# A change to a kernel

A Trainium2 kernel in Tile. Each change is traced through the code before it is run; then its result is given, and at the end why.

## The inputs

From the reference program:

~~~python
D_MODEL = 1024
BATCH = 1
SEQ = 512
DEPTH = 1
ROPE_THETA = 500000.0
NORM_EPS = 1e-6
MLA_HEADS = 8
MLA_NOPE = 64
MLA_ROPE = 32
MLA_V = 64
KV_LORA = 4 * MLA_V
Q_LORA = 3 * KV_LORA
ATTN_Q_BLOCK = 128
MOBA_HEADS = 8
MOBA_HD = 64
MOBA_ROT = MOBA_HD // 4
MOBA_BLOCK = 256
MOBA_TOPK = 3
MOBA_Q_CHUNK = 32
N_GROUPS = 4
EXPERTS_PER_GROUP = 8
N_EXPERTS = N_GROUPS * EXPERTS_PER_GROUP
EXPERT_TOPK = 2
EXPERT_FF = 256
EXPERT_BLOCK = 256
IN_SPLITS = (Q_LORA, KV_LORA, MLA_ROPE,
             MOBA_HEADS * MOBA_HD, MOBA_HEADS * MOBA_HD, MOBA_HEADS * MOBA_HD,
             D_MODEL, D_MODEL)
IN_WIDTH = sum(IN_SPLITS)
kernel_name = 'hybrid_mla_moba_hmoe_block'
_drawn_inputs = setup_inputs
def setup_inputs(seed: int = 0) -> dict:
    key = jax.random.key(seed)
    ks = jax.random.split(key, 20)
    f32 = jnp.float32
    L = DEPTH
    def dense(k, shape, fan_in):
        return jax.random.normal(k, shape, f32) * fan_in ** -0.5
    def gain(k, shape):
        return 1.0 + 0.02 * jax.random.normal(k, shape, f32)
    return {
        'x': jax.random.normal(ks[0], (BATCH, SEQ, D_MODEL), f32),
        'attn_norm': gain(ks[1], (L, D_MODEL)),
        'w_in': dense(ks[2], (L, D_MODEL, IN_WIDTH), D_MODEL),
        'q_norm': gain(ks[3], (L, Q_LORA)),
        'w_uq': dense(ks[4], (L, Q_LORA, MLA_HEADS * (MLA_NOPE + MLA_ROPE)), Q_LORA),
        'kv_norm': gain(ks[5], (L, KV_LORA)),
        'w_ukv': dense(ks[6], (L, KV_LORA, MLA_HEADS * (MLA_NOPE + MLA_V)), KV_LORA),
        'w_o_mla': dense(ks[7], (L, MLA_HEADS * MLA_V, D_MODEL), MLA_HEADS * MLA_V),
        'w_o_moba': dense(ks[8], (L, MOBA_HEADS * MOBA_HD, D_MODEL), MOBA_HEADS * MOBA_HD),
        'w_out': dense(ks[9], (L, D_MODEL, D_MODEL), D_MODEL),
        'ffn_norm': gain(ks[10], (L, D_MODEL)),
        'w_router_group': dense(ks[11], (L, D_MODEL, N_GROUPS), D_MODEL),
        'b_router_group': 0.01 * jax.random.normal(ks[12], (L, N_GROUPS), f32),
        'w_router_expert': dense(ks[13], (L, N_GROUPS, D_MODEL, EXPERTS_PER_GROUP), D_MODEL),
        'b_router_expert': 0.01 * jax.random.normal(ks[14], (L, N_GROUPS, EXPERTS_PER_GROUP), f32),
        'w_exp_gate': dense(ks[15], (L, N_EXPERTS, D_MODEL, EXPERT_FF), D_MODEL),
        'w_exp_up': dense(ks[16], (L, N_EXPERTS, D_MODEL, EXPERT_FF), D_MODEL),
        'w_exp_down': dense(ks[17], (L, N_EXPERTS, EXPERT_FF, D_MODEL), EXPERT_FF),
        'final_norm': gain(ks[18], (D_MODEL,)),
    }
def setup_inputs(seed=0):
    import zlib
    import numpy as np
    out = dict(_drawn_inputs(seed))
    spreads = {}
    factors = {'attn_norm': 4.088,
     'q_norm': 5.575,
     'kv_norm': 8.0,
     'b_router_group': 27.408,
     'b_router_expert': 29.28,
     'final_norm': 8.433,
     'ffn_norm': 8.0}
    for name, (base, spread) in spreads.items():
        noise = np.random.default_rng([zlib.crc32(name.encode()), seed]).standard_normal(out[name].shape)
        drawn = base * np.exp(spread * noise) if base else spread * noise
        out[name] = jnp.asarray(drawn.astype(out[name].dtype))
    for name, factor in factors.items():
        out[name] = (out[name] * factor).astype(out[name].dtype)
    return out
~~~

## The kernel

This version passes the check below. Parts that the changes do not touch are left out, as marked.

~~~python
import math
from contextlib import ExitStack
import numpy as np
import concourse.bass as bass
import concourse.tile as tile
from concourse import mybir
from concourse.masks import make_identity
F32 = mybir.dt.float32
F32R = mybir.dt.float32r
BF16 = mybir.dt.bfloat16
F16 = mybir.dt.float16
I32 = mybir.dt.int32
U32 = mybir.dt.uint32
AF = mybir.ActivationFunctionType
ALU = mybir.AluOpType
AX = mybir.AxisListType
PSUM = bass.MemoryType.PSUM
P = 128
T = 512
NT = T // P
D = 1024
KD = D // P
QL, KVL, KR = 768, 256, 32
CC = QL + KVL + KR
H = 8
EPS = 1e-6
NEG = -1e30
NE = 32
NH = 18
class Layer:
    def __init__(self, ctx, tc, io):
        self.ctx, self.tc, self.nc, self.io = ctx, tc, tc.nc, io
    def evac_split(self, hi, lo, ps):
        nc = self.nc
        nc.scalar.copy(hi, ps)
        nc.vector.tensor_tensor(lo, ps, hi.bitcast(F32), ALU.subtract)
    def rstd(self, ss, n):
        nc = self.nc
        r = self.small.tile([P, 1], F32, name="rstd", tag="rstd", bufs=4)
        nc.gpsimd.tensor_scalar(r, ss, 1.0 / n, EPS, ALU.mult, ALU.add)
        nc.gpsimd.tensor_tensor(r, r, self.mhalf, ALU.pow)
        return r
    def load_split(self, src, shape, gain=None):
        nc = self.nc
        n = int(np.prod(shape))
        raw = self.wp.tile([P, n], F32, name="wraw", tag="wraw")
        hi = self.wp.tile([P, n], F32R, name="whi", tag="whi")
        lo = self.wp.tile([P, n], F32R, name="wlo", tag="wlo")
        rv, hv, lv = (w.rearrange("p (a b) -> p a b", a=shape[0]) for w in (raw, hi, lo))
        nc.sync.dma_start(rv, src)
        if gain is None:
            nc.scalar.copy(hi, raw)
            nc.vector.tensor_tensor(lo, raw, hi.bitcast(F32), ALU.subtract)
        else:
            for k in range(shape[0]):
                g = gain[:, k:k + 1]
                nc.scalar.mul(hv[:, k], rv[:, k], g)
                nc.vector.scalar_tensor_tensor(lv[:, k], rv[:, k], g, hv[:, k].bitcast(F32), ALU.mult, ALU.subtract)
        return hv, lv
    def half(self, name, dt=F32, shape=(2048,)):
        return self.big.tile([P] + list(shape), dt, name=name, tag="big")
    def ktiles(self, name, dt=F32, n=2):
        hs = [self.half(name, dt, (4, T)) for _ in range(n)]
        return hs
    def proj(self, w, groups, act_hi, act_lo, ncols, evac, gain):
        nc = self.nc
        ps = [self.acc.tile([P, 512], F32, name="pacc", tag="acc") for _ in range(NT)]
        ktot = sum(groups)
        k0 = 0
        for nk in groups:
            if self.first_w:
                hi, lo = self.first_w.pop(0)
            else:
                hi, lo = self.load_split(w(k0, nk), (nk, ncols), gain[:, k0:k0 + nk])
            for t in range(NT):
                ts = slice(t * P, (t + 1) * P)
                for k in range(nk):
                    kk = k0 + k
                    nc.tensor.matmul(ps[t][:, :ncols], act_hi[kk // 4][:, kk % 4, ts], hi[:, k], start=kk == 0, stop=False)
                    nc.tensor.matmul(ps[t][:, :ncols], act_hi[kk // 4][:, kk % 4, ts], lo[:, k], start=False, stop=False)
                    nc.tensor.matmul(ps[t][:, :ncols], act_lo[kk // 4][:, kk % 4, ts], hi[:, k], start=False, stop=kk == ktot - 1)
                if kk == ktot - 1:
                    evac(t, ps[t])
            k0 += nk
    def rope(self, dst, src, cc, ss, nh, half, f):
        nc = self.nc
        r = 2 * half
        t1 = self.rw.tile([P, nh, r], F32, name="rope1", tag="rope1", bufs=1)
        t2 = self.rw.tile([P, nh, r], F32, name="rope2", tag="rope2", bufs=1)
        def mul(o, a, b):
            nc.vector.scalar_tensor_tensor(o, a, f, b.unsqueeze(1).to_broadcast([P, nh, b.shape[1]]),
                                           ALU.mult, ALU.mult)
        mul(t1, src, cc)
        mul(t2[:, :, 0:half], src[:, :, half:r], ss[:, 0:half])
        mul(t2[:, :, half:r], src[:, :, 0:half], ss[:, half:r])
        nc.vector.tensor_tensor(dst, t1, t2, ALU.add)
    def setup(self):
        nc, tc, ctx, io = self.nc, self.tc, self.ctx, self.io
        self.const = ctx.enter_context(tc.tile_pool(name="const", bufs=1, side="left"))
        self.small = ctx.enter_context(tc.tile_pool(name="small", bufs=1, side="left"))
        self.big = ctx.enter_context(tc.tile_pool(name="big", bufs=16, side="left"))
        c = self.const
        self.ident = c.tile([P, P], F32, name="ident")
        make_identity(nc, self.ident)
        self.mhalf = c.tile([P, 1], F32, name="mhalf")
        nc.gpsimd.memset(self.mhalf, -0.5)
    def load_consts(self):
        nc, io, c = self.nc, self.io, self.rw
        self.mask = c.tile([P, T], BF16, name="mask", bufs=1)
        nc.gpsimd.dma_start(self.mask, io["mask"])
        self.rt = c.tile([P, NT, 96], F32, name="ropet", bufs=1)
        nc.sync.dma_start(self.rt, io["rope"].rearrange("(t p) c -> p t c", p=P))
        self.ccA = [self.rt[:, t, 0:32] for t in range(NT)]
        self.ssA = [self.rt[:, t, 32:64] for t in range(NT)]
        self.ccB = [self.rt[:, t, 64:80] for t in range(NT)]
        self.ssB = [self.rt[:, t, 80:96] for t in range(NT)]
    def normed_T(self):
        nc, io = self.nc, self.io
        self.hT = (self.ktiles("hThi", F32R), self.ktiles("hTlo", F32R))
        xs = [self.half("xs", F32, (2, D)) for _ in range(2)]
        junk = self.half("junk", F32, (2, D))
        self.ms = self.half("ms")
        g = self.ms[:, 0:2 * KD].rearrange("p (a j) -> p a j", a=2)
        nc.scalar.dma_start(g[:, 0], io["attn_norm"][0].rearrange("(j p) -> p j", p=P))
        nc.scalar.dma_start(g[:, 1, 0:6], io["q_norm"][0].rearrange("(j p) -> p j", p=P))
        nc.scalar.dma_start(g[:, 1, 6:8], io["kv_norm"][0].rearrange("(j p) -> p j", p=P))
        warm = self.mp.tile([P, 512], F32, name="ptr", tag="m")
        for i in range(10):
            nc.tensor.transpose(warm[:, 0:P], self.ident, self.ident)
        self.first_w = []
        with self.tc.manual_schedule(engines={mybir.EngineType.SP}):
            for t in range(NT):
                nc.sync.dma_start(xs[t // 2][:, t % 2], io["x"][0, t * P:(t + 1) * P, :])
                if t < 2:
                    self.first_w.append(self.load_split(self.w_in_view(0, CC // 3)(2 * t, 2), (2, CC // 3),
                                                        g[:, 0, 2 * t:2 * t + 2]))
            self.first_w.append(self.load_split(self.w_in_view(0, CC // 3)(4, 4), (4, CC // 3), g[:, 0, 4:8]))
        self.gx, self.gc = g[:, 0], g[:, 1]
        self.r = self.ms[:, 64:64 + 3 * NT].rearrange("p (a t) -> p a t", a=3)
        for t in range(NT):
            xt = xs[t // 2][:, t % 2]
            self.transpose_split(xt, KD, self.hT, 0, t)
            self.norm_factor(self.r[:, 0, t:t + 1], xt, junk[:, t % 2], D)
    def norm_factor(self, r, x, junk, n):
        nc = self.nc
        nc.scalar.activation(junk, x, AF.Square, accum_out=r)
        nc.gpsimd.tensor_scalar(r, r, 1.0 / n, EPS, ALU.mult, ALU.add)
        nc.gpsimd.tensor_tensor(r, r, self.mhalf, ALU.pow)
    def transpose_split(self, src, nblk, dst, k0, t):
        nc = self.nc
        g = 0
        while g < nblk:
            n = min(4 - (k0 + g) % 4, nblk - g)
            ps = self.mp.tile([P, 512], F32, name="ptr", tag="m")
            for j in range(n):
                nc.tensor.transpose(ps[:, j * P:(j + 1) * P], src[:, (g + j) * P:(g + j + 1) * P], self.ident)
            i, o = divmod(k0 + g, 4)
            hi, lo = (d[i][:, o:o + n, t * P:(t + 1) * P] for d in dst)
            self.evac_split(hi, lo, ps[:, :n * P].rearrange("p (a b) -> p a b", b=P))
            g += n
    def w_in_view(self, c0, nc_):
        w = self.io["w_in"][0]
        def v(k0, nk):
            return w[k0 * P:(k0 + nk) * P, c0:c0 + nc_].rearrange("(j p) f -> p j f", p=P)
        return v
    def mla_compress(self):
        nc = self.nc
        craw = [self.half("craw", F32, (2, D)) for _ in range(2)]
        self.kr = self.ms[:, 128:256].rearrange("p (t c) -> p t c", t=NT)
        W = CC // 3
        for ch in range(3):
            c0 = ch * W
            def evac(t, ps, c0=c0):
                n = min(W, D - c0)
                r = self.r[:, 0, t:t + 1]
                nc.scalar.mul(craw[t // 2][:, t % 2, c0:c0 + n], ps[:, :n], r)
                if n < W:
                    self.rope(self.kr[:, t].unsqueeze(1), ps[:, n:W].unsqueeze(1), self.ccA[t], self.ssA[t], 1, 16, r)
            self.proj(self.w_in_view(c0, W), (4, 4) if ch else (2, 2, 4), *self.hT, W, evac, self.gx)
        self.cT = (self.ktiles("cThi", F32R), self.ktiles("cTlo", F32R))
        junk = self.half("junk2", F32, (2, D))
        for t in range(NT):
            cr = craw[t // 2][:, t % 2]
            self.transpose_split(cr[:, QL:], KVL // P, self.cT, QL // P, t)
            self.transpose_split(cr[:, 0:QL], QL // P, self.cT, 0, t)
            self.norm_factor(self.r[:, 2, t:t + 1], cr[:, QL:D], junk[:, t % 2, QL:D], KVL)
            self.norm_factor(self.r[:, 1, t:t + 1], cr[:, 0:QL], junk[:, t % 2, 0:QL], QL)
        self.Rb = self.ms[:, 512:512 + T]
        ps = self.mp.tile([P, 512], F32, name="ptr", tag="m")
        for t in range(NT):
            nc.tensor.matmul(ps[:, t * P:(t + 1) * P], self.r[:, 0, t:t + 1].to_broadcast([P, P]), self.ident,
                             start=True, stop=True)
        nc.vector.tensor_copy(self.Rb, ps)
    def mla_qkv(self):
        nc, io = self.nc, self.io
        self.V = [self.half("Va", F32, (NT, 512)), None]
        self.kT = self.ktiles("kT")
        self.qT = self.ktiles("qT")
        wkv = io["w_ukv"][0]
        for ch in range(2):
            def evac(t, ps, ch=ch):
                pv = ps.rearrange("p (h c) -> p h c", c=128)
                kc = self.rw.tile([P, 4, 96], F32, name="kc", tag="rw")
                r = self.r[:, 2, t:t + 1]
                nc.vector.tensor_scalar(self.V[0][:, t, ch * 256:(ch + 1) * 256].rearrange("p (h c) -> p h c", c=64),
                                        pv[:, :, 64:128], r, None, ALU.mult)
                nc.scalar.mul(kc[:, :, 0:64], pv[:, :, 0:64], r)
                nc.gpsimd.tensor_copy(kc[:, :, 64:96], self.kr[:, t].unsqueeze(1).to_broadcast([P, 4, 32]))
                self.head_T(kc, self.kT[ch], t)
# ... lines 210 to 212 left out
        for ch in range(2):
            def evac(t, ps, ch=ch):
                pv = ps[:, :384].rearrange("p (h c) -> p h c", c=96)
                qr = self.rw.tile([P, 4, 96], F32, name="qr", tag="rw")
                r = self.r[:, 1, t:t + 1]
                nc.scalar.mul(qr[:, :, 0:64], pv[:, :, 0:64], r)
                self.rope(qr[:, :, 64:96], pv[:, :, 64:96], self.ccA[t], self.ssA[t], 4, 16, r)
                self.head_T(qr, self.qT[ch], t)
            self.proj(lambda k0, nk, ch=ch: wq[k0 * P:(k0 + nk) * P, ch * 384:(ch + 1) * 384]
                      .rearrange("(j p) f -> p j f", p=P), (3, 3), *self.cT, 384, evac, self.gc)
    def head_T(self, src, dst, t):
        nc = self.nc
        ps = self.mp.tile([P, 512], F32, name="ptr", tag="m")
        for h in range(4):
            nc.tensor.transpose(ps[0:96, h * P:(h + 1) * P], src[:, h], self.ident)
        nc.vector.tensor_copy(dst[0:96, :, t * P:(t + 1) * P],
                              ps[0:96].rearrange("p (a b) -> p a b", b=P))
    def moba_qkv(self):
# ... lines 231 to 233 left out
        for which in range(2):
            def evac(t, ps, which=which):
                pv = ps.rearrange("p (h c) -> p h c", c=64)
                qr = self.rw.tile([P, 8, 64], F32, name="qrb", tag="rw")
                r = self.r[:, 0, t:t + 1]
                nc.scalar.mul(qr[:, :, 16:64], pv[:, :, 16:64], r)
                self.rope(qr[:, :, 0:16], pv[:, :, 0:16], self.ccB[t], self.ssB[t], 8, 8, r)
                qf = qr.rearrange("p h c -> p (h c)")
                pt = self.mp.tile([P, 512], F32, name="ptr", tag="m")
                for m in range(4):
                    nc.tensor.transpose(pt[:, m * P:(m + 1) * P], qf[:, m * P:(m + 1) * P], self.ident)
                nc.vector.tensor_copy(self.QB[which][:, :, t * P:(t + 1) * P],
                                      pt.rearrange("p (a b) -> p a b", b=P))
            self.proj(self.w_in_view(CC + which * 512, 512), (4, 4), *self.hT, 512, evac, self.gx)
        def evac_v(t, ps):
            nc.scalar.mul(self.V[1][:, t, :], ps, self.r[:, 0, t:t + 1])
        self.proj(self.w_in_view(CC + 1024, 512), (4, 4), *self.hT, 512, evac_v, self.gx)
    def attention(self, br, pairs):
        nc = self.nc
        self.oT[br] = (self.half("oThi", F32R, (4, T)), self.half("oTlo", F32R, (4, T)))
        scale = (96 if br == 0 else 64) ** -0.5
        for m in pairs:
            O = self.op.tile([P, T], F32, name="O", tag="o")
            for i in range(NT):
                n = (i + 1) * P
                qs = slice(i * P, n)
                S = [self.mp.tile([P, 512], F32, name="S", tag="m") for _ in range(2)]
# ... lines 261 to 269 left out
                PT = []
                for h in range(2):
                    E = self.rw.tile([P, T], F32, name="E", tag="E", bufs=4)
                    mx = self.small.tile([P, 1], F32, name="mx", tag="mx", bufs=8)
                    sm = self.small.tile([P, 1], F32, name="sm", tag="sm", bufs=8)
# ... lines 275 to 278 left out
                    nc.vector.reciprocal(sm, sm)
                    nc.vector.tensor_scalar(E[:, :n], E[:, :n], sm, None, ALU.mult)
                    pt = self.mp.tile([P, 512], F32, name="ptr", tag="m")
                    for k in range(i + 1):
                        nc.tensor.transpose(pt[:, k * P:(k + 1) * P], E[:, k * P:(k + 1) * P], self.ident)
                    ptb = self.rw.tile([P, T], F32, name="PT", tag="PT", bufs=3)
                    if h == 0:
                        nc.scalar.copy(ptb[:, :n], pt[:, :n])
                    else:
                        nc.vector.tensor_copy(ptb[:, :n], pt[:, :n])
                    PT.append(ptb)
                for k in range(i + 1):
                    for h in range(2):
# ... lines 292 to 295 left out
    def gate_T(self, c0):
        nc = self.nc
        G = self.ktiles("gate")
        for ch in range(4):
            hi, lo = self.load_split(self.w_in_view(c0 + ch * 256, 256)(0, KD), (KD, 256), self.gx)
            for dd in range(2):
                d = ch * 2 + dd
                ds = slice(dd * P, (dd + 1) * P)
                ps = self.acc.tile([P, 512], F32, name="pacc", tag="acc")
                for k in range(KD):
                    nc.tensor.matmul(ps, hi[:, k, ds], self.hT[0][k // 4][:, k % 4], start=k == 0, stop=False)
                    nc.tensor.matmul(ps, hi[:, k, ds], self.hT[1][k // 4][:, k % 4], start=False, stop=False)
                    nc.tensor.matmul(ps, lo[:, k, ds], self.hT[0][k // 4][:, k % 4], start=False, stop=k == KD - 1)
                nc.vector.tensor_tensor(G[d // 4][:, d % 4], ps, self.Rb, ALU.mult)
        return G
    def mix(self, Ga, Gb):
        nc, io = self.nc, self.io
        HT = T // 2
        self.mT = [[self.half(n, F32R, (KD, HT)) for _ in range(2)] for n in ("mThi", "mTlo")]
        for ch in range(4):
            cs = slice(ch * 256, (ch + 1) * 256)
            Wa = self.load_split(io["w_o_mla"][0][:, cs].rearrange("(j p) f -> p j f", p=P), (4, 256))
            Wb = self.load_split(io["w_o_moba"][0][:, cs].rearrange("(j p) f -> p j f", p=P), (4, 256))
            for dd in range(2):
                d = ch * 2 + dd
                ds = slice(dd * P, (dd + 1) * P)
                gs = []
                for G, W, br in ((Ga, Wa, 0), (Gb, Wb, 1)):
                    g = G[d // 4][:, d % 4]
                    gs.append(g)
                    nc.scalar.activation(g, g, AF.Sigmoid)
                    ps = self.acc.tile([P, 512], F32, name="pacc", tag="acc")
                    for k in range(4):
                        nc.tensor.matmul(ps, W[0][:, k, ds], self.oT[br][0][:, k], start=k == 0, stop=False)
                        nc.tensor.matmul(ps, W[0][:, k, ds], self.oT[br][1][:, k], start=False, stop=False)
                        nc.tensor.matmul(ps, W[1][:, k, ds], self.oT[br][0][:, k], start=False, stop=k == 3)
                    nc.vector.tensor_tensor(g, g, ps, ALU.mult)
                nc.vector.tensor_tensor(gs[0], gs[0], gs[1], ALU.add)
                for h in range(2):
                    m, hi, lo = gs[0][:, h * HT:(h + 1) * HT], self.mT[0][h][:, d], self.mT[1][h][:, d]
                    nc.scalar.copy(hi, m)
                    nc.vector.tensor_tensor(lo, m, hi.bitcast(F32), ALU.subtract)
    def attn_out(self):
        nc, io = self.nc, self.io
        x2 = [self.half("x2", F32, (2, D)) for _ in range(2)]
        self.x2 = [x2[t // 2][:, t % 2] for t in range(NT)]
        for t in range(NT):
            nc.sync.dma_start(self.x2[t], io["x"][0, t * P:(t + 1) * P, :])
        w = io["w_out"][0].rearrange("(j p) f -> p j f", p=P)
        def mm(ps, t, k, hi, lo):
            ah, al = (self.mT[i][t // 2][:, k, (t % 2) * P:(t % 2 + 1) * P] for i in range(2))
            nc.tensor.matmul(ps, ah, hi, start=k == 0, stop=False)
            nc.tensor.matmul(ps, ah, lo, start=False, stop=False)
            nc.tensor.matmul(ps, al, hi, start=False, stop=k == KD - 1)
        def add(t, ps, cs):
            nc.vector.tensor_tensor(self.x2[t][:, cs], self.x2[t][:, cs], ps, ALU.add)
        ps = [self.acc.tile([P, 512], F32, name="pacc", tag="acc") for _ in range(NT)]
        for g in range(2):
            hi, lo = self.load_split(w[:, 4 * g:4 * g + 4, 0:512], (4, 512))
            for t in range(NT):
                for k in range(4):
                    mm(ps[t], t, 4 * g + k, hi[:, k], lo[:, k])
                if g == 1:
                    add(t, ps[t], slice(0, 512))
        self.hf = [self.bl.tile([P, D], F32, name="hf", tag="t4") for _ in range(3)]
        self.x2T = self.bl.tile([P, D], F32, name="x2T", tag="xg", bufs=2).rearrange("p (h c) -> p h c", h=2)
        ws = [self.load_split(w[:, :, c:c + 256], (KD, 256)) for c in (512, 768)]
        self.junk = self.bl.tile([P, D], F32, name="junk", tag="xg", bufs=2)
        units = [(p, t) for p in range(2) for t in range(NT)]
        self.lg = self.op.tile([P, T], F32, name="O", tag="o")[:, 0:160].rearrange("p (t c) -> p t c", c=40)
        E = mybir.EngineType
        with self.tc.manual_schedule(engines={E.PE, E.DVE, E.Activation}):
            R = {}
            for u in range(len(units) + 2):
                here = u < len(units)
                cur = R.get(u - 1)
                old = R.pop(u - 2, None)
                if here:
                    p, t = units[u]
                    hi, lo = ws[p]
                    ps = self.acc.tile([P, 512], F32, name="pacc", tag="acc")[:, 0:256]
                    for k in range(0, 3):
                        mm(ps, t, k, hi[:, k], lo[:, k])
                if cur:
                    cur.squares()
                    cur.transposes()
                if here:
                    for k in range(3, 6):
                        mm(ps, t, k, hi[:, k], lo[:, k])
                if cur:
                    cur.products()
# ... lines 387 to 390 left out
                if here:
                    for k in range(6, KD):
                        mm(ps, t, k, hi[:, k], lo[:, k])
                    add(t, ps, slice(512 + 256 * p, 768 + 256 * p))
                    R[u] = Route(self, p, t)
# ... lines 396 to 401 left out
    def route_setup(self):
        nc, tc, io, c = self.nc, self.tc, self.io, self.const
        self.dram = dp = self.ctx.enter_context(tc.tile_pool(name="dram", bufs=1, space=bass.MemoryType.DRAM))
        self.hfd = dp.tile([T, D], F32, name="hfd")
        self.Wd = dp.tile([T, NE], F32, name="Wd")
        self.wr = c.tile([P, KD, 40], F32, name="wr")
        nc.gpsimd.memset(self.wr, 0.0)
        nc.sync.dma_start(self.wr[:, :, 0:4], io["w_router_group"][0].rearrange("(j p) g -> p j g", p=P))
        for g in range(4):
            nc.sync.dma_start(self.wr[:, :, 8 + 8 * g:16 + 8 * g],
                              io["w_router_expert"][0, g].rearrange("(j p) e -> p j e", p=P))
        self.gpj = c.tile([P, KD], F32, name="gpj")
        nc.sync.dma_start(self.gpj, io["ffn_norm"][0].rearrange("(p j) -> p j", p=P))
        gcol = c.tile([P, KD], F32, name="gcol")
        nc.sync.dma_start(gcol, io["ffn_norm"][0].rearrange("(j p) -> p j", p=P))
        nc.vector.tensor_scalar(self.gpj, self.gpj, 32.0, None, ALU.mult)
        nc.vector.tensor_scalar(gcol, gcol, 32.0, None, ALU.mult)
        nc.vector.tensor_tensor(self.wr, self.wr, gcol.unsqueeze(2).to_broadcast([P, KD, 40]), ALU.mult)
        self.rb = c.tile([P, 40], F32, name="rb")
        nc.gpsimd.memset(self.rb, -3e38)
        nc.sync.dma_start(self.rb[:, 0:4], io["b_router_group"][0:1, :].to_broadcast([P, 4]))
        nc.sync.dma_start(self.rb[:, 8:40], io["b_router_expert"].rearrange("o g e -> o (g e)")
                          .to_broadcast([P, 32]))
        self.rc = c.tile([P, 33], F32, name="rc")
        nc.sync.dma_start(self.rc, io["rconst"])
        self.iota32 = self.rc[:, 0:32]
        self.slot = self.rc[:, 32:33]
        self.tri = c.tile([P, 2, P], F16, name="tri")
        nc.gpsimd.dma_start(self.tri, io["tri"])
        self.tm = c.tile([P, T], F16, name="tm")
        nc.gpsimd.dma_start(self.tm, io["tm"])
        self.id16 = c.tile([NE, NE], F16, name="id16")
        nc.vector.tensor_copy(self.id16, self.ident[0:NE, 0:NE])
        self.M = c.tile([P, NT, NE], F16, name="M")
        self.Z = c.tile([NE, T], F16, name="Z")
        self.sq = c.tile([P, 2, NT], F32, name="sq")
        self.iotaU = c.tile([P, NE], U32, name="iotaU")
        nc.vector.tensor_copy(self.iotaU, self.iota32)
    def new_w(self):
        i = self.nw % NH
        self.nw += 1
        pool, tag = {10: (self.wp, "wraw"), 11: (self.wp, "wraw"), 12: (self.wp, "whi"),
                     13: (self.wp, "wlo")}.get(i, (self.big, "big"))
        return pool.tile([P, 2048], F32, name="w", tag=tag)
    def load(self, dst, src):
        d = self.nc.sync.dma_start(dst, src)
        if len(self.loads) >= 2:
            self.after(d, self.loads[-2])
        self.loads.append(d)
    def load_w(self, src, how):
        w = self.new_w()
        self.load(w, src.rearrange(how, p=P))
        return w
    def after(self, inst, earlier):
        self.tc.add_manual_dep(_ins(inst), _ins(earlier).name,
                               mybir.DependencyInfo(mybir.DependencyClass.Sync, mybir.DependencyReason.DATA),
                               reason="loads in flight")
    def load_gu(self, q):
        io = self.io
        ws = [[self.load_w(io[n][0, 2 * q + e], "(p j) f -> p (j f)") for e in range(2)]
              for n in ("w_exp_gate", "w_exp_up")]
        return list(zip(*ws))
    def load_d(self, q):
        if q == NE // 2 - 1:
            ws = [self.new_w() for _ in range(2)]
            for h in range(2):
                hs = slice(h * 512, h * 512 + 512)
                for e in range(2):
                    src = self.io["w_exp_down"][0, 2 * q + e].rearrange("(p j) d -> p j d", p=P)
                    self.load(ws[e].rearrange("p (j d) -> p j d", j=2)[:, :, hs], src[:, :, hs])
            return ws
        return [self.load_w(self.io["w_exp_down"][0, 2 * q + e], "(p j) d -> p (j d)") for e in range(2)]
    def slots(self, q, slot):
        nc = self.nc
        ps = self.mp.tile([P, 512], F32, name="ptr", tag="m")
        sel = self.small.tile([NE, 2, 64], F16, name="sel", tag="sel", bufs=3)
        nc.scalar.copy(sel, self.id16[:, 2 * q:2 * q + 2].unsqueeze(2).to_broadcast([NE, 2, 64]))
        nc.tensor.matmul(ps, sel.rearrange("p a b -> p (a b)"), self.Z, start=True, stop=True)
        xf = self.small.tile([P, 1], F32, name="xf", tag="xf", bufs=6)
        nc.vector.scalar_tensor_tensor(ps, ps, slot, self.tm, ALU.is_equal, ALU.mult, accum_out=xf)
        return xf
    def gather(self, q, first=False):
        nc = self.nc
        xf = self.slots(q, self.slot)
        return (xf, *self.gather_rows(xf, first))
    def gather_rows(self, xf, first):
        nc = self.nc
        xi = self.small.tile([P, 1], I32, name="xi", tag="xi", bufs=4)
        nc.gpsimd.tensor_scalar(xi, xf, 1024.0, None, ALU.add)
        xg = self.bl.tile([P, D], F32, name="xg", tag="xg", bufs=2)
        wg = self.bl.tile([P, NE], F32, name="wg", tag="wg", bufs=2)
        if first:
            nc.gpsimd.memset(xg, 0.0)
            nc.gpsimd.memset(wg, 0.0)
        for dst, src in ((xg, self.hfd), (wg, self.Wd)):
            d = nc.gpsimd.indirect_dma_start(out=dst, out_offset=None, in_=src,
                                             in_offset=bass.IndirectOffsetOnAxis(ap=xi, axis=0),
                                             bounds_check=T - 1, oob_is_err=False)
            if src is self.hfd:
                self.gathers.append(d)
        return xg, wg
    def slot_weights(self, q, wg):
        sw = self.small.tile([P, 1], F32, name="sw", tag="sw", bufs=3)
        for e in range(2):
            es = slice(64 * e, 64 * e + 64)
            self.nc.gpsimd.tensor_copy(sw[es], wg[es, 2 * q + e:2 * q + e + 1])
        return sw
    def gathered_T(self, xg, xT, g):
        nc = self.nc
        ps = self.mp.tile([P, 512], F32, name="ptr", tag="m")
        for j in range(4):
            nc.tensor.transpose(ps[:, j * P:(j + 1) * P], xg[:, (g * 4 + j) * P:(g * 4 + j + 1) * P], self.ident)
        gains = self.gpj[:, g * 4:g * 4 + 4]
        n = 2 * (1 - g)
        for j in range(n):
            nc.scalar.mul(xT[:, g * 4 + j], ps[:, j * P:(j + 1) * P], gains[:, j:j + 1])
        nc.vector.tensor_tensor(xT[:, g * 4 + n:g * 4 + 4], ps[:, n * P:].rearrange("p (a b) -> p a b", b=P),
                                gains[:, n:4].unsqueeze(2).to_broadcast([P, 4 - n, P]), ALU.mult)
    def new_xT(self):
        return self.bl.tile([P, D], F32, name="xT", tag="t4").rearrange("p (a b) -> p a b", b=P)
    def gate_up(self, gu, xT, between):
        nc = self.nc
        GU = [self.gp.tile([P, T], F32, name=n, tag=n) for n in ("G", "U")]
        a = self.bl.tile([P, 256], F32, name="a", tag="a", bufs=1)
        ap = a.rearrange("s (j p) -> s p j", p=P)
        for i in range(2):
            for j in range(KD):
                for e in range(2):
                    es = slice(64 * e, 64 * e + 64)
                    nc.tensor.matmul(GU[i][es, 0:256], xT[:, j, es], gu[e][i][:, j * 256:(j + 1) * 256],
                                     start=j == 0, stop=j == KD - 1)
                between(i * KD + j)
            gu_p = GU[i][:, 0:256].rearrange("s (p j) -> s p j", j=2)
            if i == 0:
                nc.scalar.activation(ap, gu_p, AF.Silu)
        nc.vector.tensor_tensor(ap, ap, gu_p, ALU.mult)
        return a, GU[0][:, 256:512]
    def act_T(self, a, ps):
        nc = self.nc
        for j in range(2):
            nc.tensor.transpose(ps[:, j * P:(j + 1) * P], a[:, j * P:(j + 1) * P], self.ident)
        aT = a.rearrange("p (a b) -> p a b", b=P)
        nc.scalar.copy(aT, ps.rearrange("p (a b) -> p a b", b=P))
        return aT
    def down(self, wd, aT, sw, half):
        return self.down_split(self.down_products(wd, aT, half), sw, half)
    def down_products(self, wd, aT, half):
        nc = self.nc
        yp = self.yp.tile([P, 512], F32, name="yp", tag="y")
        for j in range(2):
            for e in range(2):
                es = slice(64 * e, 64 * e + 64)
                nc.tensor.matmul(yp[es], aT[:, j, es], wd[e][:, j * D + half * 512:j * D + half * 512 + 512],
                                 start=j == 0, stop=j == 1)
        return yp
    def down_split(self, yp, sw, half):
        nc = self.nc
        yh, yl = (self.yhl[:, (2 * half + i) * 512:(2 * half + i + 1) * 512] for i in range(2))
        nc.scalar.mul(yh, yp, sw)
        nc.vector.scalar_tensor_tensor(yl, yp, sw, yh.bitcast(F32), ALU.mult, ALU.subtract)
        return yh, yl
    def one_hot(self, q, xf):
        S = self.S[:, q % 2]
        self.nc.vector.tensor_scalar(S, self.tm, xf, None, ALU.is_equal)
        return S
    def combine(self, S, y, half, t):
        nc = self.nc
        hs = slice(half * 512, half * 512 + 512)
        cp = self.cp.tile([P, 512], F32, name="cp", tag="c")
        nc.tensor.matmul(cp, S[:, t * P:(t + 1) * P], y[0], start=True, stop=False)
        nc.tensor.matmul(cp, S[:, t * P:(t + 1) * P], y[1], start=False, stop=True)
        nc.vector.tensor_tensor(self.x2[t][:, hs], self.x2[t][:, hs], cp, ALU.add)
    def experts(self):
        nc, tc = self.nc, self.tc
        NP = NE // 2
# ... lines 577 to 579 left out
        self.yhl = self.wp.tile([P, 2048], F32R, name="yhl", tag="whi")
        self.S = self.wp.tile([P, 4, T], F32R, name="S2", tag="wlo")[:, 0:2]
        with tc.manual_schedule(engines={mybir.EngineType.PE}):
# ... lines 583 to 587 left out
            for g in range(2):
                self.gathered_T(xg[0][1], xT[0], g)
            S, y, todo = None, None, []
            for q in range(NP):
                if q > 0 and q + 2 < NP:
# ... lines 593 to 598 left out
                def some(n):
                    for _ in range(min(n, len(todo))):
                        self.combine(S, y[todo[0][0]], *todo[0])
                        todo.pop(0)
                a = self.gate_up(wgu.pop(q), xT.pop(q), lambda j: some(1) if j % 2 and 3 <= j <= 13 else None)
                if q + 1 < NP:
                    xT[q + 1] = self.new_xT()
# ... lines 606 to 609 left out
                S = self.one_hot(q, xg.pop(q)[0])
                dn = wd.pop(q)
                y = [None, None]
                todo = [(h, t) for h in range(2) for t in range(NT)]
                if q == NP - 1:
# ... lines 615 to 618 left out
    def last(self, S, dn, aT, sw):
        E = mybir.EngineType
        self.out = [self.big.tile([P, 2, D], F32, name="fin", tag="big") for _ in range(2)]
        with self.tc.manual_schedule(engines={E.DVE, E.Activation}):
            yp = [self.down_products(dn, aT, h) for h in range(2)]
            y = [self.down_split(yp[0], sw, 0), None]
            self.combine(S, y[0], 0, 0)
            y[1] = self.down_split(yp[1], sw, 1)
# ... lines 627 to 635 left out
    def load_final(self):
        nc = self.nc
        self.fin = self.big.tile([P, 2, D], F32, name="fin", tag="big")
        nc.sync.dma_start(self.fin[:, 0], self.io["final_norm"].unsqueeze(0).to_broadcast([P, D]))
    def final_squares(self, t):
        ss = self.small.tile([P, 1], F32, name="ss", tag="ss", bufs=4)
        self.nc.scalar.activation(self.fin[:, 1], self.x2[t], AF.Square, accum_out=ss)
        self.rf[t] = self.rstd(ss, D)
    def final_scale(self, t):
        o = self.out[t // 2][:, t % 2]
        self.nc.vector.scalar_tensor_tensor(o, self.x2[t], self.rf[t], self.fin[:, 0], ALU.mult, ALU.mult)
        self.nc.sync.dma_start(self.io["out"][0, t * P:(t + 1) * P, :], o)
    def count_blocks(self):
        nc, c = self.nc, self.const
        ps = self.mp.tile([P, 512], F32, name="ptr", tag="m")
        for u in range(NT):
            nc.tensor.matmul(ps[0:1, 0:NE], self.tri[:, 1, 0:1], self.M[:, u], start=u == 0, stop=u == NT - 1)
        most, nb, ge = (c.tile([1, n], F32, name=m) for m, n in (("most", 1), ("nb", 1), ("ge", NE)))
        nc.vector.tensor_reduce(most, ps[0:1, 0:NE], AX.X, ALU.max)
        nc.vector.scalar_tensor_tensor(ge, self.iota32[0:1], 64.0, most.to_broadcast([1, NE]), ALU.mult, ALU.is_lt,
                                       accum_out=nb)
        self.nblk = c.tile([1, 1], I32, name="nblk")
        nc.vector.tensor_copy(self.nblk, nb)
    def overflow(self):
        nc, tc, io, c = self.nc, self.tc, self.io, self.const
        n = nc.values_load(self.nblk, min_val=0, max_val=T // 64, skip_runtime_bounds_check_because="at most 512 tokens")
        with tc.If(n > 1):
# ... lines 663 to 666 left out
            zd = self.dram.tile([NE, T], F16, name="Zd")
            nc.sync.dma_start(zd, self.Z)
            nc.gpsimd.tensor_copy(slot, self.slot)
            with tc.For_i(1, n):
                nc.gpsimd.tensor_scalar(slot, slot, 64.0, None, ALU.add)
                for e in range(2):
                    nc.gpsimd.memset(ecol[64 * e:64 * e + 64], float(e))
                with tc.For_i(0, NE, 2) as e0:
                    self.overflow_pair(e0, ov, zb, slot, ecol, zd)
            for t in range(NT):
                self.final_squares(t)
                self.final_scale(t)
    def overflow_pair(self, e0, ov, zb, slot, ecol, zd):
        nc, io = self.nc, self.io
        for e in range(2):
            es = slice(64 * e, 64 * e + 64)
            for i, n in enumerate(("w_exp_gate", "w_exp_up", "w_exp_down")):
                nc.sync.dma_start(ov[3 * e + i], io[n][0, bass.ds(e0 + e, 1)].rearrange("o (p j) f -> p (o j f)", p=P))
            nc.sync.dma_start(zb[es], zd[bass.ds(e0 + e, 1)].to_broadcast([64, T]))
        xf = self.small.tile([P, 1], F32, name="xf", tag="xf", bufs=6)
        hit = self.mp.tile([P, 512], F32, name="ptr", tag="m")
        nc.vector.scalar_tensor_tensor(hit, zb, slot, self.tm, ALU.is_equal, ALU.mult, accum_out=xf)
        xg, wg = self.gather_rows(xf, True)
        sw = self.small.tile([P, 1], F32, name="sw", tag="sw", bufs=3)
# ... lines 691 to 696 left out
        S = self.one_hot(0, xf)
# ... lines 698 to 701 left out
    def run(self):
# ... lines 703 to 705 left out
        PS = dict(space=PSUM, reuse_waits="tile")
        SB = dict(reuse_waits="tile")
        self.wp = ctx.enter_context(tc.tile_pool(name="wp", bufs=2, side="right", **SB))
        with ExitStack() as a:
            self.acc = a.enter_context(tc.tile_pool(name="acc", bufs=4, **PS))
            self.mp = a.enter_context(tc.tile_pool(name="mp", bufs=3, **PS))
            self.op = a.enter_context(tc.tile_pool(name="op", bufs=1, **PS))
            with tc.tile_pool(name="rw", bufs=2, side="left", **SB) as self.rw:
# ... lines 714 to 721 left out
            self.bl = ctx.enter_context(tc.tile_pool(name="bl", bufs=3, side="left", **SB))
# ... lines 723 to 726 left out
        self.gp = ctx.enter_context(tc.tile_pool(name="gp", bufs=1, **PS))
        self.yp = ctx.enter_context(tc.tile_pool(name="yp", bufs=2, **PS))
        self.cp = ctx.enter_context(tc.tile_pool(name="cp", bufs=2, **PS))
        self.mp = ctx.enter_context(tc.tile_pool(name="mp2", bufs=2, **PS))
        self.experts()
        self.overflow()
def _ins(x):
    return getattr(x, "ins", x)
class Route:
    def __init__(self, L, p, t):
        self.L, self.nc, self.p, self.t = L, L.nc, p, t
        self.x2, self.hf = L.x2[t], L.hf[t % 3]
        self.cols = ((0, 768), (768, D))[p]
        self.ts = slice(t * P, (t + 1) * P)
    def tmp(self, name, shape, dt=F32):
        return self.L.small.tile([P] + shape, dt, name=name, tag=name, bufs=3)
    def squares(self):
        nc, L = self.nc, self.L
        c0, c1 = self.cols
        ss = L.sq[:, self.p, self.t:self.t + 1]
        nc.scalar.activation(L.junk[:, c0:c1], self.x2[:, c0:c1], AF.Square, accum_out=ss)
        if self.p == 0:
            nc.gpsimd.tensor_scalar(ss, ss, EPS * D, None, ALU.add)
    def transposes(self):
        nc, L = self.nc, self.L
        self.xT = []
        c0, c1 = self.cols
        for a in range(c0, c1, 512):
            n = min(512, c1 - a)
            ps = L.mp.tile([P, 512], F32, name="ptr", tag="m")
            for j in range(n // P):
                nc.tensor.transpose(ps[:, j * P:(j + 1) * P], self.x2[:, a + j * P:a + (j + 1) * P], L.ident)
            xT = L.x2T[:, (a // 512 + self.p) % 2, 0:n]
            nc.scalar.copy(xT, ps[:, 0:n])
            self.xT += [(a // P + j, xT[:, j * P:(j + 1) * P]) for j in range(n // P)]
    def products(self):
        L = self.L
        self.lg = L.lg[:, self.t]
        for j, xT in self.xT:
            self.nc.tensor.matmul(self.lg, xT, L.wr[:, j], start=j == 0 and self.t == 0, stop=j == KD - 1,
                                  skip_group_check=True)
# ... lines 768 to 772 left out
        self.lv = self.tmp("lv", [40])
# ... lines 774 to 783 left out
    def choose_experts(self):
        nc, L = self.nc, self.L
        self.v8, vi = self.tmp("v8", [8]), self.tmp("vi", [8], U32)
        nc.vector.max(self.v8, self.es)
        nc.vector.max_index(vi, self.v8, self.es)
        self.Mk = self.tmp("Mk", [2, NE])
        nc.vector.tensor_tensor(self.Mk, L.iotaU.unsqueeze(1).to_broadcast([P, 2, NE]),
                                vi[:, 0:2].unsqueeze(2).to_broadcast([P, 2, NE]), ALU.is_equal)
        nc.vector.tensor_tensor(L.M[:, self.t], self.Mk[:, 0], self.Mk[:, 1], ALU.add)
        self.f = self.tmp("f", [8])
        nc.gpsimd.tensor_scalar(self.f[:, 0:1], self.g8[:, 0:1], -1.0, None, ALU.mult)
        nc.gpsimd.tensor_scalar(self.f[:, 1:2], self.v8[:, 0:1], -1.0, None, ALU.mult)
    def normed(self):
        nc, L = self.nc, self.L
        hv, xv = self.hf.rearrange("t (j p) -> t p j", p=P), self.x2.rearrange("t (p j) -> t p j", p=P)
        nc.scalar.mul(hv, xv, self.r)
        L.hf_done = (nc.scalar if self.t == NT - 1 else nc.gpsimd).dma_start(L.hfd[self.ts], self.hf)
    def ranks(self):
        nc, L, t = self.nc, self.L, self.t
        zp = L.acc.tile([P, 512], F32, name="zp", tag="acc")
        for u in range(t + 1):
            nc.tensor.matmul(zp[0:NE, 0:P], L.M[:, u], L.tri[:, int(u < t)], start=u == 0, stop=u == t)
        nc.scalar.copy(L.Z[:, self.ts], zp[0:NE, 0:P])
    def weights(self):
# ... lines 808 to 815 left out
        W = self.tmp("W", [NE])
# ... lines 817 to 821 left out
    def tab(half):
        e = (-np.arange(half, dtype=np.float32) / np.float32(half)).astype(np.float32)
        inv = np.power(np.float32(500000.0), e).astype(np.float32)
        ang = np.arange(T, dtype=np.float32)[:, None] * inv[None, :]
        c, s = np.cos(ang).astype(np.float32), np.sin(ang).astype(np.float32)
        return [c, c, -s, s]
# ... lines 828 to 841 left out
INS = ("x", "attn_norm", "w_in", "q_norm", "w_uq", "kv_norm", "w_ukv", "w_o_mla", "w_o_moba", "w_out",
       "ffn_norm", "w_router_group", "b_router_group", "w_router_expert", "b_router_expert",
       "w_exp_gate", "w_exp_up", "w_exp_down", "final_norm")
def body(tc, io):
    with ExitStack() as ctx:
        L = Layer(ctx, tc, io)
        L.setup()
        L.run()
def kernel(**inputs):
# ... lines 851 to 855 left out
    arrays, io = {}, {}
    for n, a in data.items():
        arrays[f"in_{n}_dram"] = a = np.ascontiguousarray(a)
        io[n] = nc.dram_tensor(f"in_{n}_dram", a.shape, mybir.dt.from_np(a.dtype), kind="ExternalInput").ap()
    io["out"] = nc.dram_tensor("out_0_dram", (1, T, D), F32, kind="ExternalOutput").ap()
# ... lines 861 to 865 left out
~~~

## The check

Each version is built for the chip and then run in the instruction-level simulator with its race detector on. The run must end, and the outputs must be finite and agree with the reference within bounds. A version can fail by a data race, a semaphore race, a deadlock, NaN or inf, wrong values, a read of memory that it has not written, or a refusal by the build. The simulator fills memory that was never written with NaN and refuses most reads of bytes that still belong to an earlier tile. Tile gives a tile its slot at its first write; tiles of one tag take their slots in the order in which the code first writes them, while other ready work may be reordered; a deadlock over slots is found when the kernel is built.

## Change 1, to the kernel above

~~~diff
--- before.py
+++ after.py
@@ -40,23 +40,25 @@
         nc.gpsimd.tensor_scalar(r, ss, 1.0 / n, EPS, ALU.mult, ALU.add)
         nc.gpsimd.tensor_tensor(r, r, self.mhalf, ALU.pow)
         return r
-    def load_split(self, src, shape, gain=None):
-        nc = self.nc
-        n = int(np.prod(shape))
-        raw = self.wp.tile([P, n], F32, name="wraw", tag="wraw")
-        hi = self.wp.tile([P, n], F32R, name="whi", tag="whi")
-        lo = self.wp.tile([P, n], F32R, name="wlo", tag="wlo")
-        rv, hv, lv = (w.rearrange("p (a b) -> p a b", a=shape[0]) for w in (raw, hi, lo))
-        nc.sync.dma_start(rv, src)
+    def load_raw(self, src, shape):
+        raw = self.wp.tile([P, *shape], F32, name="wraw", tag="wraw")
+        self.nc.sync.dma_start(raw, src)
+        return raw
+    def split(self, raw, gain=None):
+        nc = self.nc
+        hi = self.wp.tile(list(raw.shape), F32R, name="whi", tag="whi")
+        lo = self.wp.tile(list(raw.shape), F32R, name="wlo", tag="wlo")
         if gain is None:
             nc.scalar.copy(hi, raw)
             nc.vector.tensor_tensor(lo, raw, hi.bitcast(F32), ALU.subtract)
         else:
-            for k in range(shape[0]):
+            for k in range(raw.shape[1]):
                 g = gain[:, k:k + 1]
-                nc.scalar.mul(hv[:, k], rv[:, k], g)
-                nc.vector.scalar_tensor_tensor(lv[:, k], rv[:, k], g, hv[:, k].bitcast(F32), ALU.mult, ALU.subtract)
-        return hv, lv
+                nc.scalar.mul(hi[:, k], raw[:, k], g)
+                nc.vector.scalar_tensor_tensor(lo[:, k], raw[:, k], g, hi[:, k].bitcast(F32), ALU.mult, ALU.subtract)
+        return hi, lo
+    def load_split(self, src, shape, gain=None):
+        return self.split(self.load_raw(src, shape), gain)
     def half(self, name, dt=F32, shape=(2048,)):
         return self.big.tile([P] + list(shape), dt, name=name, tag="big")
     def ktiles(self, name, dt=F32, n=2):
@@ -122,25 +124,31 @@
         self.ms = self.half("ms")
         g = self.ms[:, 0:2 * KD].rearrange("p (a j) -> p a j", a=2)
         nc.scalar.dma_start(g[:, 0], io["attn_norm"][0].rearrange("(j p) -> p j", p=P))
+        nc.scalar.copy(self.ms[:, 16:17], self.mhalf)
+        warm = self.mp.tile([P, 512], F32, name="ptr", tag="m")
+        for i in range(12):
+            nc.tensor.transpose(warm[:, 0:P], self.ident, self.ident)
+        E = mybir.EngineType
+        groups = ((0, 2), (2, 2), (4, 4))
+        with self.tc.manual_schedule(engines={E.SP, E.Activation, E.DVE}):
+            raw = []
+            for t in range(NT):
+                nc.sync.dma_start(xs[t // 2][:, t % 2], io["x"][0, t * P:(t + 1) * P, :])
+                if t != 2:
+                    k, n = groups[len(raw)]
+                    raw.append(self.load_raw(self.w_in_view(0, CC // 3)(k, n), (n, CC // 3)))
+            self.first_w = []
+            for t in range(NT):
+                if t < 3:
+                    k, n = groups[t]
+                    self.first_w.append(self.split(raw[t], g[:, 0, k:k + n]))
+                self.transpose_split(xs[t // 2][:, t % 2], KD, self.hT, 0, t)
         nc.scalar.dma_start(g[:, 1, 0:6], io["q_norm"][0].rearrange("(j p) -> p j", p=P))
         nc.scalar.dma_start(g[:, 1, 6:8], io["kv_norm"][0].rearrange("(j p) -> p j", p=P))
-        warm = self.mp.tile([P, 512], F32, name="ptr", tag="m")
-        for i in range(10):
-            nc.tensor.transpose(warm[:, 0:P], self.ident, self.ident)
-        self.first_w = []
-        with self.tc.manual_schedule(engines={mybir.EngineType.SP}):
-            for t in range(NT):
-                nc.sync.dma_start(xs[t // 2][:, t % 2], io["x"][0, t * P:(t + 1) * P, :])
-                if t < 2:
-                    self.first_w.append(self.load_split(self.w_in_view(0, CC // 3)(2 * t, 2), (2, CC // 3),
-                                                        g[:, 0, 2 * t:2 * t + 2]))
-            self.first_w.append(self.load_split(self.w_in_view(0, CC // 3)(4, 4), (4, CC // 3), g[:, 0, 4:8]))
         self.gx, self.gc = g[:, 0], g[:, 1]
         self.r = self.ms[:, 64:64 + 3 * NT].rearrange("p (a t) -> p a t", a=3)
         for t in range(NT):
-            xt = xs[t // 2][:, t % 2]
-            self.transpose_split(xt, KD, self.hT, 0, t)
-            self.norm_factor(self.r[:, 0, t:t + 1], xt, junk[:, t % 2], D)
+            self.norm_factor(self.r[:, 0, t:t + 1], xs[t // 2][:, t % 2], junk[:, t % 2], D)
     def norm_factor(self, r, x, junk, n):
         nc = self.nc
         nc.scalar.activation(junk, x, AF.Square, accum_out=r)
~~~

### Trace

1. The diff, hunk by hunk.
 - `load_split` becomes `load_raw` (a tile of tag "wraw" and one SP DMA) plus `split` (tiles of tags "whi" and "wlo", ScalarE and VectorE work). Tiles are now `[P, a, b]` instead of `[P, n]` with rearranged views.
 - `normed_T`: a new `nc.scalar.copy(self.ms[:, 16:17], self.mhalf)`; the warm-up transposes go from 10 to 12 and move up; the q_norm and kv_norm DMAs move down.
 - `normed_T`: the manual block now covers SP, Activation and DVE. It holds the x loads, three `load_raw`, three `split` and four `transpose_split`.
 - The last loop of `normed_T` keeps only `norm_factor`; its `transpose_split` moved into the manual block.

2. Shapes. `CC` = 768 + 256 + 32 = 1056, so `CC // 3` = 352. The three raw tiles are [128, 2, 352], [128, 2, 352] and [128, 4, 352]. The source view "(j p) f -> p j f" is [128, n, 352], which matches `raw`. `raw.shape[1]` is 2, 2, 4, the same loop counts as `shape[0]` before. Each `hi[:, k]` is [128, 352], as `hv[:, k]` was. `proj` reads `hi[:, k]` with k below nk, for groups (2, 2, 4). The `gain is None` path copies the full tile in the same layout. Nothing is out of range.

3. New column write. `self.ms` is 2048 wide; g takes columns 0:16, r takes 64:76, kr takes 128:256, Rb takes 512:1024. Column 16 belongs to nobody else. `mhalf` is written by a GpSimd memset in `setup`, and is an SBUF F32 [P, 1], a legal ScalarE source. The copy closes as harmless.

4. Moved gain loads. `split` reads `g[:, 0, k:k + n]`, written by the attn_norm DMA on the scalar queue, which still stands before the block. The later DMAs write `g[:, 1, ...]`, read by `self.gc` only in `mla_qkv` onwards. No early read of unwritten gain.

5. Warm-up. Twelve transposes of `self.ident` write `warm[:, 0:P]`, 128 columns in one bank of the "m" tag (3 slots). Nobody reads it, and its release needs only those transposes. Closed.

6. SP order in the block. t=0: x0, raw0. t=1: x1, raw1. t=2: x2 only, because of `if t != 2`. t=3: x3, raw2 with `groups[2]` = (4, 4). Tag "wraw" in `wp` has `bufs=2`, so raw0 and raw1 take the two slots and raw2 waits for raw0 to be released. Could that lock? The readers of raw0 are `split(raw[0], ...)` on ScalarE and VectorE. They need raw0, g and the first whi and wlo slots, none of which waits for raw2. The x2 and x3 loads stand in front of raw2 on SP. So raw2 does get its slot.

7. Tags "whi" and "wlo". The pool line is `self.wp = ctx.enter_context(tc.tile_pool(name="wp", bufs=2, side="right", **SB))`, so each has two slots. `split` names the tiles without a `bufs` of its own. Three hi tiles are first written in the block: hi0 at t=0, hi1 at t=1, hi2 at t=2. hi0 takes slot 0 and hi1 takes slot 1. When must slot 0 be free for hi2? At the first `nc.scalar.mul(hi[:, k], raw[:, k], g)` of the third split, on ScalarE.

8. Who reads hi0 last. `self.first_w` is popped in `proj`, called first by `mla_compress` with ch=0 and groups (2, 2, 4). For the first group, hi0 and lo0 are used in `for t in range(NT)`: t = 0, 1, 2, 3, with `act_hi[kk // 4][:, kk % 4, ts]`, kk = 0 and 1. So hi0 is released only after the t=3 matmuls of group 0, which read the columns 384:512 of `self.hT[0][0]` and `self.hT[1][0]`.

9. Who writes those hT columns. `transpose_split(xs[1][:, 1], KD, self.hT, 0, 3)` does, by `evac_split`: `nc.scalar.copy(hi, ps)` on ScalarE and the subtract on VectorE. After the change this call is in the block at t=3, and the one for t=2 stands after `self.split(raw[2], ...)` in the same iteration.

10. ScalarE order in the block, by hand:
 - t=0: two muls into hi0, then two copies for hT token block 0.
 - t=1: two muls into hi1, then two copies for token block 1.
 - t=2: four muls into hi2, then two copies for token block 2.
 - t=3: two copies for token block 3.
 
 The block is `manual_schedule(engines={E.SP, E.Activation, E.DVE})`, so these engines keep the written order. The Trainium skill's PSUM page also says that ScalarE and VectorE queues are strict FIFO, so on the chip nothing behind a blocked mul overtakes it.

11. Does the ring close? The first mul into hi2 waits for slot 0 of "whi". That slot waits for the group-0 matmuls of `proj` for t=2 and t=3. Those wait for the ScalarE copies of token blocks 2 and 3. Those copies stand behind the mul into hi2 on ScalarE. The ring is closed, with no timing in it. VectorE has the same ring through "wlo": the lo2 write stands before the lo subtracts of token blocks 2 and 3, while lo0 is also read by the t=3 matmuls.

12. Could the version before the change have had the same ring? There, only SP was manual: `manual_schedule(engines={mybir.EngineType.SP})`. The third `load_split` also waited for hi0, but its muls could be held back while the ready copies of `transpose_split` went ahead on ScalarE. That freedom is what the new engine set takes away.

13. Could another escape exist? Other users of "whi" and "wlo" (`yhl`, `S2`, `new_w`) come much later and add no slots. PE is not manual, but reordering it cannot help: the t=2 and t=3 matmuls lack their operands. The partly unseen lines of `run` come around the pool lines; the printed pool line fixes `bufs=2`.

14. Remaining place: `norm_factor` after the block reads xs and writes `self.r` and junk as before. It changes nothing in the ring.

15. Weighing. The slot ring of steps 7 to 11 is met on every schedule, and it is found as the build allocates slots, before any value exists. No operand, shape or race fault was found ahead of it. The forecast is a deadlock over the third "whi" tile, resting on the manual block keeping code order on ScalarE.

Verdict before the run: it deadlocks (chance of passing: 4 in 100).

### Result

The version deadlocked.

~~~text
DeadlockException: Deadlock detected!
Tile sel_4558 (needed by I-4559, InstTensorCopy from kernel.py::486) is waiting for a slot of tag 'sel' (without tag= or offset=, a tile's tag is its name) of pool 'small' (bufs=3); all of that tag's slots are held by sel_4391, sel_4409, sel_4457.
Tile whi_161 (needed by I-163, InstActivation from kernel.py::57) is waiting for a slot of tag 'whi' (without tag= or offset=, a tile's tag is its name) of pool 'wp' (bufs=2); all of that tag's slots are held by whi_121, whi_141.
Tile ptr_192 (needed by I-193, InstMatmult from kernel.py::164) is waiting for a slot of tag 'm' of pool 'mp' (bufs=3); all of that tag's slots are held by ptr_171, ptr_178, ptr_185.
Tile wraw_388 (needed by I-389, InstDMACopy from kernel.py::45) is waiting for a slot of tag 'wraw' (without tag= or offset=, a tile's tag is its name) of pool 'wp' (bufs=2); all of that tag's slots are held by wraw_119, wraw_328.
If the tiles on a line above must be live at the same time, raise bufs= for their tag or give some of them another tag.
  line 869, in kernel: with tile.TileContext(nc) as tc:
~~~

## Trying a fix

Step 11 found this fault: `whi_161` is the third split's hi tile, needed by the ScalarE mul I-163, and `whi_121` and `whi_141` are hi0 and hi1, holding both slots (bufs=2). The repair must put the third split behind the copies of token blocks 2 and 3.

~~~diff
--- before.py
+++ after.py
@@ -140,8 +140,10 @@
             self.first_w = []
             for t in range(NT):
-                if t < 3:
+                if t < 2:
                     k, n = groups[t]
                     self.first_w.append(self.split(raw[t], g[:, 0, k:k + n]))
                 self.transpose_split(xs[t // 2][:, t % 2], KD, self.hT, 0, t)
+        k, n = groups[2]
+        self.first_w.append(self.split(raw[2], g[:, 0, k:k + n]))
         nc.scalar.dma_start(g[:, 1, 0:6], io["q_norm"][0].rearrange("(j p) -> p j", p=P))
         nc.scalar.dma_start(g[:, 1, 6:8], io["kv_norm"][0].rearrange("(j p) -> p j", p=P))
~~~

All four `transpose_split` calls now stand in the block without a third hi or lo tile before them, so the group-0 matmuls get their operands and release hi0 and lo0. The third split then follows, outside the manual order, and `first_w` keeps its order. `raw[2]` stays live longer, but two "wraw" slots suffice, since its readers wait for no later load. The other lines of the message likely only follow from this ring; a hidden second one is the remaining risk. Chance of passing: 88 in 100.

The patched version passed the check.

The pass confirms that the ring through the third `hi` tile is gone and that no second deadlock stood behind it; the patched version was not run on a chip. The patch cures the fault and gives up only the third split's place in the manual order. In the cause, "The repair must put the third split behind the copies" is too strong: by the printed lines, a third slot for "whi" and "wlo" would also open the ring, though no run tried it or its space.

## Why change 1 failed

The deciding rule is Tile's: a tile takes its slot at its first write, tiles of one tag keep code order, and a slot is freed only after the last use of the tile that held it. A manual schedule adds that each engine it names keeps the written order.

Before the change only SP was manual there, so ready copies of token blocks 2 and 3 could go ahead of the blocked muls on ScalarE, and likewise on VectorE.

On a chip. The build stops while the instructions are being ordered, so no program exists and nothing reaches a chip.

The trace in hindsight. Steps 8 to 11 decided it, and they hold: the slot of the third `hi` frees only after matmuls whose operands were queued behind its own first write.

The recount agrees: 1056 / 3 = 352, and three `hi` tiles for two slots. The message's own "(bufs=2)", with two holders named, bears out the pool line that step 13 relied on. The message does not name the "wlo" ring of step 11; the patch opens both rings at once, so no run shows that one alone. Step 12's account of the earlier freedom fits that version's pass.

To carry over. When a change puts more engines under a manual schedule, check each tile written there that must take its slot from an earlier tile of its tag: the last uses of that earlier tile must not depend on work ordered behind the new tile's first write, whether on the same engine or, on another engine that keeps its order, behind an instruction that waits for that write.
